# A change to a kernel

A Trainium2 kernel in Tile. Each change is traced through the code before it is run; then its result is given, and at the end why.

## The inputs

From the reference program:

~~~python
D_MODEL = 1024
BATCH = 1
SEQ = 512
DEPTH = 1
DEC_BATCH = 1
DEC_SEQ = 2048
PAST_LEN = 128
GRID_W = 64
D_MIX = D_MODEL
HEAD_DIM = 64
NA_HEADS = 4
NA_ROWS = 8
NA_COLS = 16
NA_WIDTH = NA_HEADS * HEAD_DIM
FN_GROUPS = 4
FN_GROUP_DIM = 64
FN_WIDTH = FN_GROUPS * FN_GROUP_DIM
MLA_HEADS = 4
MLA_Q_LORA = 256
MLA_KV_LORA = 128
MLA_NOPE = 64
MLA_ROPE = 32
MLA_V = 64
MLA_WIDTH = MLA_HEADS * MLA_V
MLA_Q_BLOCK = 128
ROPE_THETA = 10000.0
SGU_HEADS = 4
SGU_HEAD_DIM = 64
SGU_WIDTH = SGU_HEADS * SGU_HEAD_DIM
SGU_CHUNK = 128
D_IN = 3 * NA_WIDTH + FN_WIDTH + MLA_Q_LORA + MLA_KV_LORA + MLA_ROPE + 2 * SGU_WIDTH
D_FF = 2816
CONV_WIDTH = 3
ALPHA = (2 * DEPTH) ** 0.25
BETA = (8 * DEPTH) ** -0.25
LN_EPS = 1e-5
RMS_EPS = 1e-6
kernel_name = 'hymba_natten_fnet_mla_gmlp_encoder'
_drawn_inputs = setup_inputs
def setup_inputs(seed: int = 0) -> dict:
    key = jax.random.key(seed)
    ks = jax.random.split(key, 23)
    def nrm(k, shape, scale):
        return jax.random.normal(k, shape, jnp.float32) * scale
    L = DEPTH
    return {
        'x_prompt': nrm(ks[0], (BATCH, SEQ, D_MODEL), 1.0),
        'x_sample': nrm(ks[1], (DEC_BATCH, DEC_SEQ, D_MODEL), 1.0),
        'emb_ln_g': 1.0 + nrm(ks[2], (D_MODEL,), 0.05),
        'emb_ln_b': nrm(ks[3], (D_MODEL,), 0.02),
        'w_in': nrm(ks[4], (L, D_MODEL, D_IN), D_MODEL ** -0.5),
        'na_rpb': nrm(ks[5], (L, NA_HEADS, 2 * NA_ROWS - 1, 2 * NA_COLS - 1), 0.1),
        'mla_q_g': 1.0 + nrm(ks[6], (L, MLA_Q_LORA), 0.05),
        'w_uq': nrm(ks[7], (L, MLA_Q_LORA, MLA_HEADS, MLA_NOPE + MLA_ROPE), MLA_Q_LORA ** -0.5),
        'mla_kv_g': 1.0 + nrm(ks[8], (L, MLA_KV_LORA), 0.05),
        'w_ukv': nrm(ks[9], (L, MLA_KV_LORA, MLA_HEADS, MLA_NOPE + MLA_V), MLA_KV_LORA ** -0.5),
        'sgu_ln_g': 1.0 + nrm(ks[10], (L, SGU_WIDTH), 0.05),
        'sgu_ln_b': nrm(ks[11], (L, SGU_WIDTH), 0.02),
        'sgu_w': nrm(ks[12], (L, SGU_HEADS, SGU_CHUNK, SGU_CHUNK), SGU_CHUNK ** -0.5),
        'sgu_b': 1.0 + nrm(ks[13], (L, SGU_HEADS, SGU_CHUNK), 0.05),
        'w_out': nrm(ks[14], (L, D_MIX, D_MODEL), BETA * D_MIX ** -0.5),
        'ln1_g': 1.0 + nrm(ks[15], (L, D_MODEL), 0.05),
        'ln1_b': nrm(ks[16], (L, D_MODEL), 0.02),
        'w_up': nrm(ks[17], (L, D_MODEL, 2 * D_FF), D_MODEL ** -0.5),
        'conv_w': nrm(ks[18], (L, CONV_WIDTH, 2 * D_FF), 0.5),
        'conv_b': nrm(ks[19], (L, 2 * D_FF), 0.02),
        'w_down': nrm(ks[20], (L, D_FF, D_MODEL), BETA * D_FF ** -0.5),
        'ln2_g': 1.0 + nrm(ks[21], (L, D_MODEL), 0.05),
        'ln2_b': nrm(ks[22], (L, D_MODEL), 0.02),
    }
def setup_inputs(seed=0):
    import zlib
    import numpy as np
    out = dict(_drawn_inputs(seed))
    spreads = {}
    factors = {'emb_ln_b': 2.767,
     'na_rpb': 34.79,
     'mla_q_g': 8.0,
     'mla_kv_g': 8.0,
     'sgu_ln_g': 25.965,
     'sgu_ln_b': 45.545,
     'sgu_b': 18.979,
     'ln1_b': 2.792,
     'conv_b': 7.609,
     'ln2_b': 2.835}
    for name, (base, spread) in spreads.items():
        noise = np.random.default_rng([zlib.crc32(name.encode()), seed]).standard_normal(out[name].shape)
        drawn = base * np.exp(spread * noise) if base else spread * noise
        out[name] = __import__('jax').numpy.asarray(drawn.astype(out[name].dtype))
    for name, factor in factors.items():
        out[name] = (out[name] * factor).astype(out[name].dtype)
    return out
~~~

## The kernel

This version passes the check below. Parts that the changes do not touch are left out, as marked.

~~~python
import math
import numpy as np
import concourse.bass as bass
import concourse.tile as tile
from concourse import mybir
from concourse.masks import make_identity
F32 = mybir.dt.float32
F32R = mybir.dt.float32r
AF = mybir.ActivationFunctionType
ALU = mybir.AluOpType
AX = mybir.AxisListType
P = 128
D = 1024
KD = D // P
SEQS = ((0, 512), (1, 2048))
D_IN = 1952
D_FF = 2816
NF = D_FF // P
GRID_W = 64
ALPHA = 2.0 ** 0.25
LN_EPS = 1e-5
RMS_EPS = 1e-6
BIG = 1e30
RO = 5
RSZ = 800
NA_TYPES = {"A": (0, 384, 0), "B": (384, 512, -4), "C": (896, 384, -4), "P": (1280, 256, 0)}
NA_COLS = 1536
CW = (0, 8, 24, 32)
BLOCKS = ([(1, t) for t in range(5)], [(1, t) for t in range(5, 10)], [(1, t) for t in range(10, 15)],
          [(1, 15)] + [(0, t) for t in range(4)])
XW = 644
def shape_constants():
# ... lines 33 to 37 left out
    c["rope_c"] = np.tile(np.concatenate([cos.T, cos.T], axis=0), (4, 1))
    c["rope_s"] = np.tile(np.concatenate([-sin.T, sin.T], axis=0), (4, 1))
    def cs(a, b, n):
        k = (a * b) % n
        th = 2.0 * np.pi * k.astype(np.float64) / n
        return np.cos(th), np.sin(th)
    i64, i128 = np.arange(64), np.arange(128)
    C, S = cs(i64[:, None], i64[None, :], 64)
# ... lines 46 to 50 left out
    C, S = cs(i128[:, None], i128[None, :], 128)
    c["dft1"] = np.concatenate([C, -S, S, C], axis=1)
    for s, T in SEQS:
        B = T // P
        CB = P // B
        p = np.arange(P)
        C, S = cs((p % B)[:, None], i128[None, :], T)
        c[f"tw{s}"] = np.concatenate([C, C, S, -S], axis=1)
        C, S = cs(np.arange(B)[:, None], np.arange(B)[None, :], B)
# ... lines 60 to 68 left out
    for t, (q0, k0, rows) in {"A": (0, 0, 32), "B": (8, 4, 32), "C": (24, 20, 32), "P": (0, 0, 8)}.items():
# ... lines 70 to 81 left out
def bcast(ap, n):
    return bass.AP(ap.tensor, ap.offset, [list(ap.ap[0]), [0, n]] + [list(x) for x in ap.ap[1:]])
def rows(ap, n=P):
    return bass.AP(ap.tensor, ap.offset, [[0, n]] + [list(x) for x in ap.ap])
def weave(*gens):
    live = list(gens)
    while live:
        for g in list(live):
            if next(g, live) is live:
                live.remove(g)
class Builder:
    def __init__(self, tc, I, outs):
        self.tc, self.nc, self.I, self.outs = tc, tc.nc, I, outs
        self.uid = 0
    def t(self, pool, shape, tag, dt=F32, bufs=None):
        self.uid += 1
        kw = {} if bufs is None else {"bufs": bufs}
        return pool.tile(shape, dt, tag=tag, name=f"{tag}_{self.uid}", **kw)
    def load(self, out, in_):
        self.nc.sync.dma_start(out, in_)
    def store(self, out, in_):
        self.nc.sync.dma_start(out, in_)
    def hi(self, out, src, eng):
        nc = self.nc
        if eng == "act":
            nc.scalar.copy(out, src)
        elif eng == "dve":
            nc.vector.tensor_copy(out, src)
        else:
            nc.gpsimd.tensor_scalar(out, src, 1.0, 0.0, op0=ALU.mult, op1=ALU.add)
    def split(self, src, hi, lo, hi_eng="pool", lo_eng="pool"):
        nc = self.nc
        self.hi(hi, src, hi_eng)
        e = nc.gpsimd if lo_eng == "pool" else nc.vector
        e.tensor_tensor(lo, src, hi.bitcast(F32), op=ALU.subtract)
    def evac(self, ps, hi, lo):
        self.split(ps, hi, lo, "act", "dve")
    def mm3(self, ps, wh, wl, xh, xl, first, last):
        mm = self.nc.tensor.matmul
        mm(ps, wh, xh, start=first, stop=False)
        mm(ps, wh, xl, start=False, stop=False)
        mm(ps, wl, xh, start=False, stop=last)
    def rstd(self, small, out, var, eps, scale, tag):
        nc = self.nc
        s = self.t(small, list(out.shape), tag + "s")
        nc.scalar.activation(s, var, AF.Sqrt, bias=eps, scale=scale)
        nc.vector.reciprocal(out, s)
    def normalize(self, small, x, tag):
        nc = self.nc
        st = self.t(small, [P, 2, 6], tag + "st")
        for i in range(2):
            nc.vector.bn_stats(st[:, i], x[:, i * 512:(i + 1) * 512])
        mv = self.t(small, [P, 2], tag + "mv")
        nc.vector.bn_aggr(mv, st)
        r = self.t(small, [P, 1], tag + "r")
        self.rstd(small, r, mv[:, 1:2], self.eps_ln, 1.0, tag)
        nc.vector.tensor_scalar(x, x, mv[:, 0:1], r, op0=ALU.subtract, op1=ALU.mult)
    def affine(self, x, g, b, eng="pool"):
        e = self.nc.gpsimd if eng == "pool" else self.nc.vector
        e.tensor_tensor(x, x, g, op=ALU.mult)
        e.tensor_tensor(x, x, b, op=ALU.add)
    def build(self):
        tc, nc, I = self.tc, self.nc, self.I
        with tc.tile_pool(name="cst", bufs=1, reuse_waits="tile") as cst, tc.tile_pool(name="scr", bufs=1, space=bass.MemoryType.DRAM) as scr:
# ... lines 146 to 151 left out
            def const(v, tag):
                a = self.t(cst, [P, 1], tag)
                nc.vector.memset(a, v)
                return a
# ... lines 156 to 177 left out
            with tc.tile_pool(name="arena", bufs=1, reuse_waits="tile") as self.A:
                self.phase1()
                psum = tc.tile_pool(name="p2p", bufs=1, space=bass.MemoryType.PSUM, reuse_waits="tile")
                self.pp = pp = psum.__enter__()
                with tc.tile_pool(name="mps", bufs=2, reuse_waits="tile") as s1, \
                        tc.tile_pool(name="ffw", bufs=1, reuse_waits="tile") as w2, \
                        tc.tile_pool(name="ffs", bufs=2, reuse_waits="tile") as s2:
                    weave(self.mla_prep(s1), self.fourier(w2, s2))
                with tc.tile_pool(name="mls", bufs=2, reuse_waits="tile") as ms:
                    mla = self.mla(ms)
                    self.natten(mla)
                    wr = tc.tile_pool(name="wring", bufs=1, side="right", reuse_waits="tile")
                    self.wr = wr.__enter__()
                    pre = tc.tile_pool(name="pre", bufs=1, side="right", reuse_waits="tile")
# ... lines 192 to 194 left out
            with tc.tile_pool(name="p4x", bufs=1, reuse_waits="tile") as xp:
# ... lines 196 to 200 left out
            psum.__exit__(None, None, None)
    def a(self, i, shape, dt=F32):
        return self.t(self.A, shape, f"a{i}", dt)
    def phase1(self):
        tc, nc, I = self.tc, self.nc, self.I
        w_in = I["w_in"][0].rearrange("(k p) n -> p k n", p=P)
        with tc.tile_pool(name="p1w", bufs=1, reuse_waits="tile") as wp, tc.tile_pool(name="p1x", bufs=1, reuse_waits="tile") as xp, \
                tc.tile_pool(name="p1s", bufs=2, reuse_waits="tile") as sp, \
                tc.tile_pool(name="p1p", bufs=1, space=bass.MemoryType.PSUM, reuse_waits="tile") as pp:
# ... lines 210 to 215 left out
            def load_w(i):
                f, c0, n = min(i, 13), max(i - 13, 0) * P, 32 if i == 15 else P
                s0 = src_off[i]
                raw = self.t(xp, [P, KD, P], "uv", bufs=2)
                self.load(raw[:, :, :n], w_in[:, :, s0:s0 + n])
                self.split(raw[:, :, :n], wh[f][:, :, c0:c0 + n], wl[f][:, :, c0:c0 + n], "act", "dve" if i < 4 or i % 2 else "pool")
# ... lines 222 to 225 left out
            def sgu_consts():
                self.load(sg, rows(I["sgu_ln_g"][0]))
                self.load(sb, rows(I["sgu_ln_b"][0]))
                for h in range(4):
                    self.load(bsb[64 * (h % 2):64 * (h % 2) + 64, h // 2], rows(I["sgu_b"][0, h], 64))
                wraw = self.t(xp, [P, 4, P], "uv", bufs=2)
                self.load(wraw, I["sgu_w"][0].rearrange("h p q -> p h q"))
                ps = self.t(pp, [P, 4, P], "tr", bufs=2)
                for h in range(4):
                    nc.tensor.transpose(ps[:, h], wraw[:, h], self.ident)
                nc.scalar.copy(wsT, ps)
            def conv_consts():
                raw = self.t(xp, [2 * NF, 4, P], "uv", bufs=2)
                for i in range(3):
                    self.load(raw[:, i], I["conv_w"][0, i].rearrange("(f p) -> f p", p=P))
                self.load(raw[:, 3], I["conv_b"][0].rearrange("(f p) -> f p", p=P))
                ps = self.t(pp, [P, 4, 2 * NF], "tr", bufs=2)
                for i in range(4):
                    nc.tensor.transpose(ps[:, i], raw[:, i], self.ident[:2 * NF, :2 * NF])
                nc.scalar.copy(self.cc, ps)
# ... lines 246 to 262 left out
            def turn(b):
                xh, xl = [], []
                for k in range(KD):
                    ps = self.t(pp, [P, 512], "tr", bufs=2)
                    for t in range(4):
                        nc.tensor.transpose(ps[:, t * P:(t + 1) * P], xs[b][t][:, k * P:(k + 1) * P], self.ident)
                    xh.append(self.t(xp, [P, 512], "xTh", F32R, bufs=9))
                    xl.append(self.t(xp, [P, 512], "xTl", F32R, bufs=9))
                    self.evac(ps, xh[k], xl[k])
                xT[b] = xh, xl
# ... lines 273 to 361 left out
    def mla_prep(self, sp):
        tc, nc, I, pp = self.tc, self.nc, self.I, self.pp
# ... lines 364 to 366 left out
        def scaled(raw, g, hi, lo):
            nc.gpsimd.tensor_scalar(hi, raw, g, 0.0, op0=ALU.mult, op1=ALU.add)
            nc.vector.scalar_tensor_tensor(lo, raw, g, hi.bitcast(F32), op0=ALU.mult, op1=ALU.subtract)
        uq = I["w_uq"][0].rearrange("(k p) h e -> p k h e", p=P)
        wraw = self.a(11, [P, 3, 512])
        raw = wraw[:, 0:2]
# ... lines 373 to 392 left out
        for s, T in SEQS:
            for b in range(T // 512):
# ... lines 395 to 424 left out
                def qproj(m):
                    ps = self.t(pp, [P, 512], "s", bufs=3)
                    for k in range(2):
                        sl = slice(m * P, (m + 1) * P)
                        self.mm3(ps, uqh[:, k, sl], uql[:, k, sl], ch[:, k], cl[:, k], k == 0, k == 1)
                    return ps
# ... lines 431 to 463 left out
                nc.gpsimd.tensor_tensor(kro[:, :, 0:16], x1, cb, op=ALU.mult)
                nc.gpsimd.tensor_tensor(tmp[:, :, 0:16], x2, sn, op=ALU.mult)
                nc.gpsimd.tensor_tensor(kro[:, :, 16:32], x1, sn, op=ALU.mult)
                nc.gpsimd.tensor_tensor(tmp[:, :, 16:32], x2, cb, op=ALU.mult)
                nc.gpsimd.tensor_tensor(kro[:, :, 0:16], kro[:, :, 0:16], tmp[:, :, 0:16], op=ALU.subtract)
                nc.gpsimd.tensor_tensor(kro[:, :, 16:32], kro[:, :, 16:32], tmp[:, :, 16:32], op=ALU.add)
                ps = self.t(pp, [P, 512], "t", bufs=3)
                for t in range(4):
                    nc.tensor.transpose(ps[0:32, t * P:(t + 1) * P], kro[:, t], self.ident)
                q = self.t(sp, [P, 512], "q", bufs=3)
                nc.scalar.copy(q[0:32], ps[0:32])
                self.store(self.Kr[s][:, tsl], q[0:32])
                yield
    def natten(self, nxt):
        with self.tc.tile_pool(name="naw", bufs=1, reuse_waits="tile") as wp, self.tc.tile_pool(name="nas", bufs=2, reuse_waits="tile") as sp:
            self.natten_body(wp, sp, nxt)
    def natten_body(self, wp, sp, ahead):
        nc, I, pp = self.nc, self.I, self.pp
        rt = self.t(wp, [4, RSZ // 32, 32], "rt")
        nc.vector.memset(rt, 0.0)
        self.load(rt[:, RO:RO + 15, 0:31], I["na_rpb"][0])
        nc.vector.tensor_scalar(rt, rt, -1.0, None, op0=ALU.mult)
        self.store(self.R, rt.rearrange("h a b -> h (a b)"))
        zero = self.t(wp, [P, 512], "zero", F32R)
        nc.vector.memset(zero.bitcast(F32), 0.0)
        grid = lambda a: a.rearrange("p (r c) -> p r c", c=GRID_W)
        na_mask = I["na_mask"].rearrange("p (a b) -> p a b", a=3)
        CFG = [dict(T=512, nr=8, types="P", ch0=(0,), lo=1280, n=256, ilo=(0, 0), nrep=(1, 1)),
# ... lines 492 to 495 left out
        def raw(s, j, i):
            a = self.a((3, 4)[cnt["raw"] % 2], [P, CFG[s]["T"]])
            cnt["raw"] += 1
            self.load(a, self.z[s][2 * i + j])
            return a
        def prologue_qk(s, j, eng):
            T, nrt = CFG[s]["T"], len(CFG[s]["types"])
            qraw, kraw = raw(s, j, 0), raw(s, j, 1)
            ix = ((11, 12, 0, 1), (2, 5, 6, 7))[j]
            qh, ql = [self.a(x, [P, nrt, 4, P], F32R) for x in ix[:2]]
            kh, kl = [self.a(x, [P, T], F32R) for x in ix[2:]]
            for i in range(nrt):
                src = qraw.rearrange("p (i r c q) -> p i c r q", r=8, c=4, q=16)[:, i]
                dh, dl = [a[:, i].rearrange("p c (r q) -> p c r q", q=16)[:, :, ::-1, ::-1] for a in (qh, ql)]
                self.split(src, dh, dl, "act", "dve" if s == 0 or j == 0 else "pool")
            self.split(kraw, kh, kl, "act", eng)
            st["qk", s, j] = (qh, ql, kh, kl)
            st["v", s, j] = raw(s, j, 2)
        def prologue_v(s, j, c):
# ... lines 515 to 522 left out
            for k0 in range(0, nch, 4):
                n = min(4, nch - k0)
                ps = self.t(pp, [P, 4, 2, 64], "t", bufs=3)
                for k in range(n):
                    kk = k0 + k
                    nc.tensor.transpose(ps[:, k].rearrange("p h d -> p (h d)"), vc[:, kk * P:(kk + 1) * P], self.ident)
                ksl = slice(k0, k0 + n)
                nc.scalar.copy(vr[:, ksl, :, 0], ps[:, :n])
                nc.vector.tensor_tensor(vr[:, ksl, :, 1], ps[:, :n], vp[:, ksl, :, 0], op=ALU.subtract)
            st["vr", s, j, c] = vr
        def table(s, j, c, hh):
            C = CFG[s]
# ... lines 535 to 544 left out
            for ty in sorted(set(C["types"])):
                off, n, ro = NA_TYPES[ty]
                a0 = h * RSZ + (RO + ro) * 32 - 8 * ct
                self.load(tbl[:, off - lo_c:off - lo_c + n],
                          bass.AP(self.R.tensor, self.R.offset + a0, [[32, 8], [1, 16], [1, n]]))
            (nc.gpsimd if s else nc.vector).tensor_tensor(tbl, tbl, st["mask"], op=ALU.add)
            st["tbl", s, h, ct] = tbl
        def scores(u):
            s, j, c, hh, i = u
            C = CFG[s]
            h, ct = 2 * j + hh, (0, 1, 1, 2)[c]
            hs = slice(64 * hh, 64 * hh + 64)
            qh, ql, kh, kl = st["qk", s, j]
            off, n, _ = NA_TYPES[C["types"][i]]
            off -= C["lo"]
            c0 = C["ch0"][i]
            ps = self.t(pp, [P, 512], "s", bufs=3)
            ksl = [grid(a)[hs, 4 * c0:4 * c0 + n // 32, CW[c]:CW[c] + 32] for a in (kh, kl)]
            self.mm3(ps[:, :n], qh[hs, i, c], ql[hs, i, c], ksl[0], ksl[1], True, True)
            E = self.t(sp, [P, 512], "E", bufs=5)
            m = self.t(sp, [P, 1], "nam", bufs=6)
            nc.vector.tensor_tensor_reduce(E[:, :n], ps[:, :n], st["tbl", s, h, ct][:, off:off + n], 1.0, self.high,
                                           op0=ALU.add, op1=ALU.min, accum_out=m)
            sm = self.t(sp, [P, 1], "nasm", bufs=6)
            nc.scalar.activation(E[:, :n], E[:, :n], AF.Exp, bias=m, scale=-1.0, accum_out=sm)
            r = self.t(sp, [P, 1], "nar", bufs=6)
            nc.vector.reciprocal(r, sm)
            nc.gpsimd.tensor_scalar(E[:, :n], E[:, :n], r, 0.0, op0=ALU.mult, op1=ALU.add)
            st["E", u] = E
        def flip(u):
            s, j, c, hh, i = u
            C = CFG[s]
# ... lines 577 to 581 left out
            E = st.pop(("E", u))
# ... lines 583 to 589 left out
        def values(s, j, c, hh):
            C = CFG[s]
            nrt, nch = len(C["types"]), C["nr"] // 4
            ph, pl = st.pop(("p", s, j, c, hh))
            vr = st["vr", s, j, c]
            v = lambda k: vr[:, k, hh].rearrange("p a d -> p (a d)")
            po = self.t(pp, [P, 512], "o", bufs=2)
            if nrt > 1:
                nc.tensor.matmul(po, v(0), zero, start=True, stop=False)
            for k in range(nch):
                w = C["nrep"][k] * P
                a0 = k * 256 + C["ilo"][k] * P
                osl = po[:, C["ilo"][k] * P:C["ilo"][k] * P + w]
                nc.tensor.matmul(osl, v(k), ph[:, a0:a0 + w], start=k == 0 and nrt == 1, stop=False)
                nc.tensor.matmul(osl, v(k), pl[:, a0:a0 + w], start=False, stop=k == nch - 1)
            if c == 0 and hh == 0:
                st["oT"] = self.t(sp, [P, C["T"]], "oT", bufs=1)
            nn = nrt * P
            hs, ho = slice(64 * hh, 64 * hh + 64), slice(64 - 64 * hh, 128 - 64 * hh)
            hb = self.t(sp, [P, 512], "hb", bufs=1)
            nc.scalar.copy(hb[hs, :nn], po[ho, :nn])
            dst = st["oT"].rearrange("p (r c q) -> p r c q", c=4, q=16)[hs, :, c]
            nc.vector.tensor_tensor(dst, po[hs, :nn].rearrange("p (r q) -> p r q", q=16),
                                    hb[hs, :nn].rearrange("p (r q) -> p r q", q=16), op=ALU.add)
            if c == 3 and hh == 1:
                self.store(self.mix[s][P * j:P * j + P], st["oT"])
        groups = [(s, j, c, hh) for s in range(2) for j in range(2) for c in range(4) for hh in range(2)]
        LAG = 3
        pend = []
        units = [g + (i,) for g in groups for i in range(len(CFG[g[0]]["types"]))]
        prologue_qk(0, 0, "dve")
        prologue_v(0, 0, 0)
        table(0, 0, 0, 0)
        for x in range(len(units) + LAG + 1):
            if x < len(units):
                u = units[x]
                s, j, c, hh, i = u
                if i == 0:
                    gi = groups.index(u[:4])
                    nxt = groups[gi + 1] if gi + 1 < len(groups) else None
                    if nxt:
                        if nxt[3] == 0 and nxt[2] > 0:
                            prologue_v(*nxt[:3])
                        if nxt[2] == 0 and nxt[3] == 0:
                            prologue_v(*nxt[:3])
                        table(*nxt)
                    if c == 1 and hh == 0 and (s, j) != (1, 1):
                        nj = (0, 1) if (s, j) == (0, 0) else (1, 0) if (s, j) == (0, 1) else (1, 1)
                        st["want"] = nj
                    if c == 3 and hh == 0 and (s, j) != (1, 1):
                        prologue_qk(*st["want"], "pool")
                scores(u)
                if x == len(units) - 12:
                    next(ahead)
            if pend and pend[0][0] <= x:
                values(*pend.pop(0)[1])
            y = x - LAG
            if 0 <= y < len(units):
                flip(units[y])
                s, j, c, hh, i = units[y]
                if i == len(CFG[s]["types"]) - 1:
                    pend.append((x + 1, (s, j, c, hh)))
        for p in pend:
            values(*p[1])
    def fourier(self, wp, sp):
        tc, nc, I, pp = self.tc, self.nc, self.I, self.pp
        def table(name, n):
            raw = self.t(wp, [P, n], "raw_" + name[:4])
            self.load(raw, I[name])
            hi = self.t(wp, [P, n], "h_" + name, F32R)
            lo = self.t(wp, [P, n], "l_" + name, F32R)
            self.split(raw, hi, lo)
            return hi, lo
        d0 = table("dft0", 256)
        d1 = table("dft1", 512)
        d2 = [table(f"dft2{s}", 256) for s, _ in SEQS]
        for s, T in SEQS:
            B = T // P
            CB = P // B
            tw = self.t(wp, [P, 512], "tw", bufs=2)
            self.load(tw, I[f"tw{s}"])
            for j in range(2):
# ... lines 672 to 675 left out
                for i in range(0, T, 512):
                    self.split(f[:, i:i + 512], fh[:, i:i + 512], fl[:, i:i + 512], "act", "pool")
                zh = self.t(sp, [P, 256, B], "zh", F32R, bufs=1)
                zl = self.t(sp, [P, 256, B], "zl", F32R, bufs=1)
                fv = [a.rearrange("p (t b) -> p t b", b=B) for a in (fh, fl)]
                for b in range(0, B, 2):
                    ps = self.t(pp, [P, 2, 256], "s", bufs=3)
                    for i in range(2):
                        lh, ll = fv[0][:, :, b + i], fv[1][:, :, b + i]
                        nc.tensor.matmul(ps[:, i], lh, d0[0], start=True, stop=False)
                        nc.tensor.matmul(ps[:, i], lh, d0[1], start=False, stop=False)
                        nc.tensor.matmul(ps[:, i], ll, d0[0], start=False, stop=True)
                    oh, ol = [a[:, :, b:b + 2].rearrange("p x t -> p t x") for a in (zh, zl)]
                    self.evac(ps, oh, ol)
                zv = [a.rearrange("p (g r c) b -> p g r (c b)", g=2, r=2) for a in (zh, zl)]
                nct = 64 // CB
                for q4 in range(2 * nct // 4):
                    Yh = self.t(sp, [P, 4, 2, P], "Yh", F32R)
                    Yl = self.t(sp, [P, 4, 2, P], "Yl", F32R)
                    for q2 in range(2):
                        ps = self.t(pp, [P, 2, 2, P], "t", bufs=3)
                        for q in range(2):
                            x = q4 * 4 + q2 * 2 + q
                            g, ct = x // nct, x % nct
                            o = ps[:, q].rearrange("p r k -> p (r k)")
                            for ri in range(2):
                                zsl = [a[:, g, ri, ct * P:(ct + 1) * P] for a in zv]
                                dsl = [a[:, ri * 256:(ri + 1) * 256] for a in d1]
                                self.mm3(o, zsl[0], zsl[1], dsl[0], dsl[1], ri == 0, ri == 1)
                        A = self.t(sp, [P, 2, 2, P], "A", bufs=2)
                        Bm = self.t(sp, [P, 2, 2, P], "Bm", bufs=2)
                        ta = tw[:, 0:256].rearrange("p (r k) -> p r k", r=2)
                        tb = tw[:, 256:512].rearrange("p (r k) -> p r k", r=2)
                        nc.vector.tensor_tensor(A, ps, bcast(ta, 2), op=ALU.mult)
                        nc.vector.tensor_tensor(Bm, ps[:, :, ::-1], bcast(tb, 2), op=ALU.mult)
                        (nc.gpsimd if s == 1 and j == 1 else nc.vector).tensor_tensor(A, A, Bm, op=ALU.add)
                        qs = slice(2 * q2, 2 * q2 + 2)
                        nc.scalar.copy(Yh[:, qs], A)
                        nc.vector.tensor_tensor(Yl[:, qs], A, Yh[:, qs].bitcast(F32), op=ALU.subtract)
                    po = self.t(pp, [P, 4, P], "o", bufs=2)
                    for ri in range(2):
                        dsl = [a[:, ri * P:(ri + 1) * P] for a in d2[s]]
                        self.mm3(po, dsl[0], dsl[1], Yh[:, :, ri], Yl[:, :, ri], ri == 0, ri == 1)
                    ob = self.t(sp, [P, 4, P], "ob")
                    nc.scalar.copy(ob, po)
                    m = self.mix[s]
                    x0 = j * 2 * nct + q4 * 4
                    self.store(bass.AP(m.tensor, m.offset + (256 + x0 * CB) * T, [[P, P], [CB * T, 4], [1, P]]), ob)
                    yield
    def mla(self, sp):
        nc, pp = self.nc, self.pp
        QG = 256
        units = [(s, h, g, q) for s, T in SEQS[::-1] for h in range(4) for g in range(T // QG) for q in range(2)]
        K, V, Q, E, PT, PO = {}, {}, {}, {}, {}, {}
        nk = lambda s: SEQS[s][1] // 512
        cnt = {"K": 0, "V": 0, "E": 0, "PT": 0}
        ring = {"K": (11, 12, 0), "V": (1, 9), "E": (3, 4, 8), "PT": (10, 2, 5, 6, 7)}
        def slot(name, shape, dt):
            r = ring[name]
            i = r[cnt[name] % len(r)]
            cnt[name] += 1
            return self.a(i, shape, dt)
        def load_k(s, h, c):
            csl = slice(c * 512, c * 512 + 512)
            raw = self.t(sp, [P, 512], "raw", bufs=3)
            self.load(raw[0:64], self.K[s][h // 2, 64 * (h % 2):64 * (h % 2) + 64, csl])
            self.load(raw[64:96], self.Kr[s][:, csl])
            if c % 2 == 0:
                K[s, h] = K.get((s, h), []) + [slot("K", [96, 2, min(2, nk(s)), 512], F32R)]
            k = K[s, h][c // 2][:, :, c % 2]
            self.split(raw[0:96], k[:, 0], k[:, 1], "act", "dve" if h == 0 else "pool")
            K[s, h, c] = k
        def load_v(s, h):
            n = nk(s)
            v = slot("V", [P, 4 * n, 2, 64], F32R)
            for c in range(n):
                raw = self.t(sp, [P, 4, 64], "raw", bufs=3)
                self.load(raw, self.V[s][c * 512:c * 512 + 512, 64 * h:64 * h + 64].rearrange("(t p) e -> p t e", p=P))
                t4 = slice(4 * c, 4 * c + 4)
                self.split(raw, v[:, t4, 0], v[:, t4, 1], "act", "pool")
            V[s, h] = v
        def load_q(s, h, g):
            gsl = slice(g * QG, g * QG + QG)
            raw = self.t(sp, [P, QG], "raw", bufs=3)
            self.load(raw[0:64], self.Q[s][h // 2, 64 * (h % 2):64 * (h % 2) + 64, gsl])
            self.load(raw[64:96], self.Q[s][2, 32 * h:32 * h + 32, gsl])
            q = self.t(sp, [96, 2, QG], "Q", F32R, bufs=3)
            self.split(raw[0:96], q[:, 0], q[:, 1])
            Q[s, h, g] = q
        def scores(u, c):
            s, h, g, q = u
            if c == 0:
                E[u] = (slot("E", [P, 512 * nk(s)], F32), self.t(sp, [P, nk(s)], "m4", bufs=3))
            e, m4 = E[u]
            qsl = slice(q * P, (q + 1) * P)
            qt, kt = Q[s, h, g], K[s, h, c]
            ps = self.t(pp, [P, 512], "s", bufs=3)
            self.mm3(ps, qt[:, 0, qsl], qt[:, 1, qsl], kt[:, 0], kt[:, 1], True, True)
            nc.vector.tensor_scalar(e[:, c * 512:c * 512 + 512], ps, 1.0, self.low, op0=ALU.mult, op1=ALU.max,
                                    accum_out=m4[:, c:c + 1])
        def softmax(u):
            s, h, g, q = u
            e, m = E[u]
            rq = self.rq[s][:, g * (QG // P) + q:g * (QG // P) + q + 1]
            if nk(s) > 1:
                m = self.t(sp, [P, 1], "mm", bufs=3)
                nc.vector.tensor_reduce(m, E[u][1], axis=AX.X, op=ALU.max)
            nm = self.t(sp, [P, 1], "mnm", bufs=3)
            nc.vector.tensor_scalar(nm, m, rq, -1.0, op0=ALU.mult, op1=ALU.mult)
            sm = self.t(sp, [P, 1], "msm", bufs=3)
            nc.scalar.activation(e, e, AF.Exp, bias=nm, scale=rq, accum_out=sm)
            r = self.t(sp, [P, 1], "mrc", bufs=3)
            nc.vector.reciprocal(r, sm)
            nc.gpsimd.tensor_scalar(e, e, r, 0.0, op0=ALU.mult, op1=ALU.add)
        def turn(u, c):
            s, h, g, q = u
            if q == 0:
                pt2 = slot("PT", [P, 2, 4, QG], F32R)
                PT[s, h, g, c] = [pt2[:, 0], pt2[:, 1]]
            e = E[u][0]
            ph, pl = [x[:, :, q * P:(q + 1) * P] for x in PT[s, h, g, c]]
            pt = self.t(pp, [P, 4, P], "t", bufs=3)
            for k in range(4):
                kk = c * 4 + k
                nc.tensor.transpose(pt[:, k], e[:, kk * P:(kk + 1) * P], self.ident)
            if c == 0 and nk(s) > 1 and q == 0:
                pf = self.t(sp, [P, 4, P], "pf", bufs=1)
                nc.scalar.copy(pf, pt)
                self.split(pf, ph, pl)
            else:
                self.evac(pt, ph, pl)
        def values(grp, c):
            s, h, g = grp
            n = nk(s)
            if c == 0:
                PO[grp] = self.t(pp, [P, QG], "o", bufs=2)
            ph, pl = PT.pop((s, h, g, c))
            for k in range(4):
                v = V[s, h][:, 4 * c + k].rearrange("p a d -> p (a d)")
                nc.tensor.matmul(PO[grp], v, ph[:, k], start=c == 0 and k == 0, stop=False)
                nc.tensor.matmul(PO[grp], v, pl[:, k], start=False, stop=c == n - 1 and k == 3)
        def finish(grp):
            s, h, g = grp
            po = PO.pop(grp)
            hb = self.t(sp, [64, QG], "mhb", bufs=1)
            nc.scalar.copy(hb, po[64:128])
            o = self.t(sp, [64, QG], "om", bufs=1)
            nc.vector.tensor_tensor(o, po[0:64], hb, op=ALU.add)
            self.store(self.mix[s][512 + 64 * h:512 + 64 * h + 64, g * QG:g * QG + QG], o)
        LAG = 2
        N = len(units)
        seen = set()
        def once(f, *a):
            if (f, a) not in seen:
                seen.add((f, a))
                f(*a)
        for c in range(4):
# ... lines 833 to 836 left out
        for x in range(N + LAG + 1):
            a = units[x] if x < N else None
            b = units[x - LAG] if 0 <= x - LAG < N else None
            p = units[x - LAG - 1][:3] if x > LAG and x - LAG <= N and units[x - LAG - 1][3] == 1 else None
            if a:
                s, h, g, q = a
                for c in range(nk(s)):
                    once(load_k, s, h, c)
                once(load_q, s, h, g)
                if q == 1:
                    n = units[x + 1] if x + 1 < N else None
                    if n:
                        once(load_q, *n[:3])
                if (g, q) == (0, 1):
                    once(load_v, s, h)
                    n = (s, h + 1) if h < 3 else (s - 1, 0)
                    if n[0] >= 0:
                        for c in range(min(2, nk(n[0]))):
                            once(load_k, *n, c)
                if s == 1 and h == 2 and (g, q) == (0, 0):
                    self.load_wout()
            for c in range(4):
                if a and c < nk(a[0]):
                    scores(a, c)
                if b and c < nk(b[0]):
                    turn(b, c)
                if p and c < nk(p[0]):
                    values(p, c)
            if a:
                softmax(a)
            if p:
                finish(p)
            yield
    def wtile(self):
        return self.t(self.wr, [P, KD, P], "w", F32R, bufs=16)
    def wload(self, src, hi_eng="act", lo_eng="pool"):
        raw = self.t(self.wr, [P, KD, P], "wraw", bufs=2)
        self.load(raw, src)
        hi, lo = self.wtile(), self.wtile()
        self.split(raw, hi, lo, hi_eng, lo_eng)
        return hi, lo
    def load_wout(self):
        wo = self.I["w_out"][0].rearrange("(k p) (a n) -> p k a n", p=P, a=KD)
        self.wout = [self.wload(wo[:, k], "act", "pool") for k in range(KD)]
    def outproj(self, xp):
        tc, nc, I, pp = self.tc, self.nc, self.I, self.pp
        flat = lambda a: a.rearrange("p k n -> p (k n)")
        with tc.tile_pool(name="p3", bufs=2, reuse_waits="tile") as sp:
            g_bc = self.t(sp, [P, D], "ln1g", bufs=1)
            b_bc = self.t(sp, [P, D], "ln1b", bufs=1)
            self.load(g_bc, rows(I["ln1_g"][0]))
            self.load(b_bc, rows(I["ln1_b"][0]))
            wout = self.wout
            for s, T in SEQS[::-1]:
                mix = self.mix[s].rearrange("(k p) t -> p k t", p=P)
                for t in range(T // P):
                    tl = slice(t * P, (t + 1) * P)
                    early = s == 1 and t < 1
                    raw = self.t(self.wr, [P, KD, P], "wraw", bufs=2) if early else self.t(sp, [P, KD, P], "mraw", bufs=2)
                    self.load(raw, mix[:, :, tl])
                    mh, ml = [self.t(self.pre if early else sp, [P, KD, P], x, F32R) for x in ("mh", "ml")]
                    self.split(raw, mh, ml, "act", "dve")
                    if (s, t) in BLOCKS[0]:
                        x = self.t(xp, [P, D], "acc", bufs=10)
                        self.x2sb[s, t] = x
                    else:
                        x = self.t(sp, [P, D], "x", bufs=2)
                    self.load(x, self.y1[s][tl])
                    for nn in range(2):
                        ps = self.t(pp, [P, 512], "t", bufs=3)
                        nsl = slice(nn * 512, nn * 512 + 512)
                        for k in range(KD):
                            a, b = [flat(w)[:, nsl] for w in wout[k]]
                            nc.tensor.matmul(ps, mh[:, k], a, start=k == 0, stop=False)
                            nc.tensor.matmul(ps, mh[:, k], b, start=False, stop=False)
                            nc.tensor.matmul(ps, ml[:, k], a, start=False, stop=k == KD - 1)
                        nc.vector.scalar_tensor_tensor(x[:, nsl], x[:, nsl], ALPHA, ps, op0=ALU.mult, op1=ALU.add)
                    self.normalize(sp, x, "ln1")
                    self.affine(x, g_bc, b_bc)
                    self.store(self.x2[s][tl], x)
                    if (s, t) == BLOCKS[1][1]:
                        self.prologue(xp, 0)
    def ffn_consts(self, xp):
        self.x2sb, self.ready = {}, {}
        xh = self.t(xp, [P, KD, XW], "xh", F32R)
        xl = self.t(xp, [P, KD, XW], "xl", F32R)
        self.fc = (xh, xl)
    def prologue(self, xp, bi):
        nc, pp = self.nc, self.pp
        xh, xl = self.fc
        def edge(c, s, row):
            if row < 0 or row >= SEQS[s][1]:
                for x in (xh, xl):
                    nc.gpsimd.memset(x[:, :, c:c + 1].bitcast(F32), 0.0)
                return
            e = self.t(xp, [P, KD, 1], "edge", bufs=2)
            nc.sync.dma_start(e[:, :, 0], self.x2[s][row].rearrange("(k p) -> p k", p=P), allow_slow_non_contiguous=True)
            self.split(e, xh[:, :, c:c + 1], xl[:, :, c:c + 1])
        tiles = BLOCKS[bi]
        col, acc = {}, {}
        c = 0
        for i, (s, t) in enumerate(tiles):
            if i == 0 or tiles[i - 1][0] != s:
                edge(c, s, t * P - 1)
                c += 1
            x = self.x2sb.get((s, t))
            if x is None:
                x = self.t(xp, [P, D], "acc", bufs=10)
                self.load(x, self.x2[s][t * P:(t + 1) * P])
            acc[s, t] = x
            col[s, t] = c
            for k4 in range(2):
                ps = self.t(pp, [P, 4, P], "o", bufs=2)
                for k in range(4):
                    kk = k4 * 4 + k
                    nc.tensor.transpose(ps[:, k], x[:, kk * P:(kk + 1) * P], self.ident)
                sl = (slice(None), slice(k4 * 4, k4 * 4 + 4), slice(c, c + P))
                self.evac(ps, xh[sl], xl[sl])
            c += P
        s, t = tiles[-1]
        edge(c, s, (t + 1) * P)
        c += 1
        w = c + c % 2
        if w > c:
            edge(c, 0, -1)
        self.ready[bi] = (col, acc, c - 2, w)
    def ffn(self, xp):
        nc, I, pp = self.nc, self.I, self.pp
        flat = lambda a: a.rearrange("p k n -> p (k n)")
        wup = I["w_up"][0].rearrange("(k p) n -> p k n", p=P)
        wdn = I["w_down"][0].rearrange("(f p) (a n) -> p f a n", p=P, a=KD)
        xh, xl = self.fc
        cw, cb = self.cc, self.cc[:, 3]
        def epilogue(st, x, last, i):
            s, t = st
            self.normalize(sp, x, "ln2")
            nc.gpsimd.tensor_tensor(x, x, g_bc, op=ALU.mult)
            nc.vector.tensor_tensor(x, x, b_bc, op=ALU.add)
            self.store(self.outs[s][0, t * P:(t + 1) * P], x)
        sp_cm = self.tc.tile_pool(name="p4s", bufs=2, reuse_waits="tile")
        sp = sp_cm.__enter__()
        g_bc = self.t(sp, [P, D], "ln2g", bufs=1)
        b_bc = self.t(sp, [P, D], "ln2b", bufs=1)
        self.load(g_bc, rows(I["ln2_g"][0]))
        self.load(b_bc, rows(I["ln2_b"][0]))
        groups = [list(range(f, f + 2)) for f in range(0, 18, 2)] + [list(range(18, 22))]
        for bi, tiles in enumerate(BLOCKS):
            last = bi == len(BLOCKS) - 1
            col, acc, n, w = self.ready[bi]
            half = (w // 2 + 1) // 2 * 2
            chunks = [(0, half), (half, w - half)]
            for fs in groups:
                gs = []
                for f in fs:
                    cc = []
                    for part in range(2):
# ... lines 993 to 995 left out
                        for c0, cn in chunks:
                            ps = self.t(pp, [P, 512], "s", bufs=3)
                            for k in range(KD):
                                self.mm3(ps[:, :cn], uh[:, k], ul[:, k], xh[:, k, c0:c0 + cn], xl[:, k, c0:c0 + cn], k == 0, k == KD - 1)
                            nc.scalar.copy(hb[:, c0:c0 + cn], ps[:, :cn])
                        c = self.t(sp, [P, XW], f"c{part}")
                        nc.vector.tensor_scalar(c[:, :n], hb[:, 0:n], cw[:, 0, ft:ft + 1], cb[:, ft:ft + 1], op0=ALU.mult, op1=ALU.add)
                        nc.vector.scalar_tensor_tensor(c[:, :n], hb[:, 1:n + 1], cw[:, 1, ft:ft + 1], c[:, :n], op0=ALU.mult, op1=ALU.add)
                        nc.vector.scalar_tensor_tensor(c[:, :n], hb[:, 2:n + 2], cw[:, 2, ft:ft + 1], c[:, :n], op0=ALU.mult, op1=ALU.add)
                        cc.append(c)
                    nc.scalar.activation(cc[0][:, :n], cc[0][:, :n], AF.Gelu_apprx_tanh)
                    nc.vector.tensor_tensor(cc[0][:, :n], cc[0][:, :n], cc[1][:, :n], op=ALU.mult)
                    gh = self.t(sp, [P, XW], "gh", F32R, bufs=5)
                    gl = self.t(sp, [P, XW], "gl", F32R, bufs=5)
                    nc.scalar.copy(gh[:, :n], cc[0][:, :n])
                    nc.vector.tensor_tensor(gl[:, :n], cc[0][:, :n], gh[:, :n].bitcast(F32), op=ALU.subtract)
                    dh, dl = self.wload(wdn[:, f])
                    gs.append((gh, gl, flat(dh), flat(dl)))
                if fs is groups[-1] and not last:
                    self.prologue(xp, bi + 1)
                for st in tiles:
                    o = col[st] - 1
                    x = acc[st]
                    tl = slice(o, o + P)
                    for nn in range(2):
                        nsl = slice(nn * 512, nn * 512 + 512)
                        ps = self.t(pp, [P, 512], "t", bufs=3)
                        for a, (gh, gl, dh, dl) in enumerate(gs):
                            nc.tensor.matmul(ps, gh[:, tl], dh[:, nsl], start=a == 0, stop=False)
                            nc.tensor.matmul(ps, gh[:, tl], dl[:, nsl], start=False, stop=False)
                            nc.tensor.matmul(ps, gl[:, tl], dh[:, nsl], start=False, stop=a == len(gs) - 1)
                        if fs[0] == 0:
                            nc.vector.scalar_tensor_tensor(x[:, nsl], x[:, nsl], ALPHA, ps, op0=ALU.mult, op1=ALU.add)
                        else:
                            nc.vector.tensor_tensor(x[:, nsl], x[:, nsl], ps, op=ALU.add)
            for i, st in enumerate(tiles):
                epilogue(st, acc[st], last, i)
        sp_cm.__exit__(None, None, None)
_INS = ['x_prompt', 'x_sample', 'emb_ln_g', 'emb_ln_b', 'w_in', 'na_rpb', 'mla_q_g', 'w_uq', 'mla_kv_g', 'w_ukv',
        'sgu_ln_g', 'sgu_ln_b', 'sgu_w', 'sgu_b', 'w_out', 'ln1_g', 'ln1_b', 'w_up', 'conv_w', 'conv_b', 'w_down',
        'ln2_g', 'ln2_b']
_OUTS = [((1, 512, 1024), 'float32'), ((1, 2048, 1024), 'float32')]
def kernel(**inputs):
    import concourse.bacc as _bacc
    from concourse.bass_utils import run_bass_kernel_spmd as _run
    nc = _bacc.Bacc("TRN2", target_bir_lowering=False, num_devices=1)
    arrays, I, outs = {}, {}, []
    host = {name: np.ascontiguousarray(inputs[name]) for name in _INS}
    host.update(shape_constants())
    for name, a in host.items():
        arrays[f"in_{name}_dram"] = a
        I[name] = nc.dram_tensor(f"in_{name}_dram", a.shape, mybir.dt.from_np(a.dtype), kind="ExternalInput").ap()
    for i, (shape, dtype) in enumerate(_OUTS):
        outs.append(nc.dram_tensor(f"out_{i}_dram", shape, mybir.dt.from_np(np.dtype(dtype)), kind="ExternalOutput").ap())
    with tile.TileContext(nc, schedule_with_timeline_sim=True) as tc:
        Builder(tc, I, outs).build()
    r = _run(nc, [arrays], core_ids=[0])
    return tuple(r.results[0][f"out_{i}_dram"] for i in range(len(_OUTS)))
~~~

## The check

Each version is built for the chip and then run in the instruction-level simulator with its race detector on. The run must end, and the outputs must be finite and agree with the reference within bounds. A version can fail by a data race, a semaphore race, a deadlock, NaN or inf, wrong values, a read of memory that it has not written, or a refusal by the build. The simulator fills memory that was never written with NaN and refuses most reads of bytes that still belong to an earlier tile. Tile gives a tile its slot at its first write; tiles of one tag take their slots in the order in which the code first writes them, while other ready work may be reordered; a deadlock over slots is found when the kernel is built.

## Change 1, to the kernel above

~~~diff
--- before.py
+++ after.py
@@ -729,9 +729,10 @@
         K, V, Q, E, PT, PO = {}, {}, {}, {}, {}, {}
         nk = lambda s: SEQS[s][1] // 512
         cnt = {"K": 0, "V": 0, "E": 0, "PT": 0}
-        ring = {"K": (11, 12, 0), "V": (1, 9), "E": (3, 4, 8), "PT": (10, 2, 5, 6, 7)}
-        def slot(name, shape, dt):
-            r = ring[name]
+        rings = ({"K": (0, 1), "V": (9, 8), "E": (3, 4), "PT": (2, 5, 6, 7)},
+                 {"K": (11, 12, 0), "V": (1, 9), "E": (3, 4, 8), "PT": (10, 2, 5, 6, 7)})
+        def slot(s, name, shape, dt):
+            r = rings[s][name]
             i = r[cnt[name] % len(r)]
             cnt[name] += 1
             return self.a(i, shape, dt)
@@ -741,13 +742,13 @@
             self.load(raw[0:64], self.K[s][h // 2, 64 * (h % 2):64 * (h % 2) + 64, csl])
             self.load(raw[64:96], self.Kr[s][:, csl])
             if c % 2 == 0:
-                K[s, h] = K.get((s, h), []) + [slot("K", [96, 2, min(2, nk(s)), 512], F32R)]
+                K[s, h] = K.get((s, h), []) + [slot(s, "K", [96, 2, min(2, nk(s)), 512], F32R)]
             k = K[s, h][c // 2][:, :, c % 2]
             self.split(raw[0:96], k[:, 0], k[:, 1], "act", "dve" if h == 0 else "pool")
             K[s, h, c] = k
         def load_v(s, h):
             n = nk(s)
-            v = slot("V", [P, 4 * n, 2, 64], F32R)
+            v = slot(s, "V", [P, 4 * n, 2, 64], F32R)
             for c in range(n):
                 raw = self.t(sp, [P, 4, 64], "raw", bufs=3)
                 self.load(raw, self.V[s][c * 512:c * 512 + 512, 64 * h:64 * h + 64].rearrange("(t p) e -> p t e", p=P))
@@ -765,7 +766,7 @@
         def scores(u, c):
             s, h, g, q = u
             if c == 0:
-                E[u] = (slot("E", [P, 512 * nk(s)], F32), self.t(sp, [P, nk(s)], "m4", bufs=3))
+                E[u] = (slot(s, "E", [P, 512 * nk(s)], F32), self.t(sp, [P, nk(s)], "m4", bufs=3))
             e, m4 = E[u]
             qsl = slice(q * P, (q + 1) * P)
             qt, kt = Q[s, h, g], K[s, h, c]
@@ -790,7 +791,7 @@
         def turn(u, c):
             s, h, g, q = u
             if q == 0:
-                pt2 = slot("PT", [P, 2, 4, QG], F32R)
+                pt2 = slot(s, "PT", [P, 2, 4, QG], F32R)
                 PT[s, h, g, c] = [pt2[:, 0], pt2[:, 1]]
             e = E[u][0]
             ph, pl = [x[:, :, q * P:(q + 1) * P] for x in PT[s, h, g, c]]
@@ -882,10 +883,6 @@
         tc, nc, I, pp = self.tc, self.nc, self.I, self.pp
         flat = lambda a: a.rearrange("p k n -> p (k n)")
         with tc.tile_pool(name="p3", bufs=2, reuse_waits="tile") as sp:
-            g_bc = self.t(sp, [P, D], "ln1g", bufs=1)
-            b_bc = self.t(sp, [P, D], "ln1b", bufs=1)
-            self.load(g_bc, rows(I["ln1_g"][0]))
-            self.load(b_bc, rows(I["ln1_b"][0]))
             wout = self.wout
             for s, T in SEQS[::-1]:
                 mix = self.mix[s].rearrange("(k p) t -> p k t", p=P)
@@ -902,6 +899,12 @@
                     else:
                         x = self.t(sp, [P, D], "x", bufs=2)
                     self.load(x, self.y1[s][tl])
+                    if early:
+                        g_bc = self.t(sp, [P, D], "ln1g", bufs=1)
+                        b_bc = self.t(sp, [P, D], "ln1b", bufs=1)
+                    elif (s, t) == (1, 1):
+                        self.load(g_bc, rows(I["ln1_g"][0]))
+                        self.load(b_bc, rows(I["ln1_b"][0]))
                     for nn in range(2):
                         ps = self.t(pp, [P, 512], "t", bufs=3)
                         nsl = slice(nn * 512, nn * 512 + 512)
~~~

### Trace

1. Hunks in order.
   - `ring` becomes `rings`, a pair indexed by `s`. Entry 1 equals the old ring. Entry 0, for the 512-token sequence, is K (0,1), V (9,8), E (3,4), PT (2,5,6,7). `slot` takes `s`; `cnt` stays shared.
   - `load_k`, `load_v`, `scores` and `turn` pass `s`; shapes are unchanged. Arena tags a0..a9 are touched.
   - `outproj`: the tiles and loads of `g_bc`, `b_bc` (tags ln1g, ln1b) leave the head of the pool.
   - Inside the token-tile loop, `if early:` makes the two tiles and `elif (s, t) == (1, 1):` issues the two loads.

2. Names and sizes of the rings. All four `slot` calls carry `s`, which is bound in each function. The s=0 tiles are small: K is [96,2,1,512], 4 KiB per partition; V is [P,4,2,64], 2 KiB; E is 2 KiB; PT is [P,2,4,256], 8 KiB. Tags 2, 5, 6, 7 already carry PT tiles of that same shape. Tags 0, 1, 9, 3, 4, 8 already carry s=1 K, V and E tiles of 8 KiB. No tag grows.

3. Sequence s=1 runs first (`SEQS[::-1]`) with the old ring, so its part is unchanged. At the change to s=0 the counts are as follows. K: two tiles per head, 8 taken, so K[0,0] takes index 0, tag a0. V: 4 taken, so V[0,0] takes a9. E: 4·8·2 = 64 units, so unit 64 takes a3. PT: 32 groups times 4 = 128, so the first s=0 PT takes a2.

4. Does K[0,0] on a0 meet a live tile? The s=1 K tiles 5, 6, 7 sit on a0, a11, a12; tile 5 belongs to head 2. The prefetch comes at head 3's `(g, q) == (0, 1)`, after all of head 2's scores in program order. K[0,1] on a1 follows V[1,2], whose values were traced earlier still. K[0,2] on a0 is loaded during head 1, after head 0's scores. These waits point backwards only.

5. Does V[0,0] on a9 meet a live tile? V[1,3] was V number 3, on a9. `load_v(0, 0)` is written at x=65; the last `values` of (1,3) come at x=66, since unit 63 is reached at x − LAG − 1 = 63. So V[0,0]'s first write, the ACT copy in `split`, waits for matmuls written later. Can those matmuls wait on it? They need PT of (1,3,7), which needs E of units 62 and 63, whose K, Q and V are all loaded. The blocked load keeps one of three "raw" buffers, and nothing on that path needs "raw". With other ready work free to move ahead, no cycle is shown.

6. E, first s=0 units. Unit 63 is E number 63, 63 mod 3 = 0, tag a3; unit 64 also takes a3. `turn` of 63 comes at x=65, after `scores` of 64. The DVE write of E[64] therefore waits for transposes written later. Those need E[63], a "t" bank and a PT tile; none comes from unit 64. Unit 64 keeps one of three "s" banks. In the steady state with two slots, unit x shares a tag with x−2, and `scores(a, c)` stands before `turn(b, c)` of x−2 in the same trip. The transposes again depend only on the finished softmax of x−2. This costs overlap and may order things tightly, but the edge does not close into a loop.

7. PT, first s=0 group. Tiles 126 and 127 of s=1 are on a2 and a5 (126 mod 5 = 1, 127 mod 5 = 2). `turn(64, 0)` at x=66 wants a2 before `values(p, 2)` of the same trip has been written. That matmul waits for PT of (1,3,7) and an "o" bank, not for unit 64's evacuation. The held "t" bank is one of three. Afterwards tags 2, 5, 6, 7 rotate with a tile living about three trips against a reuse distance of four groups, which leaves room. V[0,1] on a8 follows E[62], long turned.

8. Now the moved loads. The loop starts `for s, T in SEQS[::-1]`, so (s, t) = (1, 0) is the first trip. `early = s == 1 and t < 1` is True there. The branch makes `g_bc` and `b_bc` and writes nothing; being `if`/`elif`, the load branch is not taken. Is anything else filling ln1g before use? The only writers of these tiles in the printed code are `self.load(g_bc, rows(I["ln1_g"][0]))` and its companion, both under `(s, t) == (1, 1)`.

9. What does trip (1, 0) read? After the two `nn` halves and `self.normalize(sp, x, "ln1")`, the unconditional `self.affine(x, g_bc, b_bc)` runs `tensor_tensor(x, x, g, op=ALU.mult)` on GpSimd, then the add with `b`. Both read all [128, 1024] of tiles with no earlier write in program order. Can the load of trip 1 be moved ahead of this read? It is written after it, so dependency tracking sees write-after-read and orders the load behind the reader. Scheduling freedom does not rescue the order.

10. Consequence. The p3 pool opens on memory that was never written or last held other tiles, and `g_bc` has no first write before the read. The bytes are either NaN fill or another tile's data. Were the read let through, x of (1, 0) would become NaN, stored to `self.x2` and kept as an FFN accumulator, and would reach output 1. Trips (1, 1) onwards read after the loads and are sound.

11. Legality of the rest: the two loads keep their operands and queue; `g_bc` is bound before (1, 1). Left-out lines 833 to 836 and the body of `natten`'s flip do not write ln1g.

12. Weighing. The ring change lengthens waits across the sequence switch but shows no closed cycle; a slot deadlock there is possible only if the builder does not reorder. The read of `g_bc` and `b_bc` at (1, 0) before their only write is certain on every schedule. The forecast is a refusal of a read of never-written or foreign bytes, with NaN or a build-time complaint about the unplaced tile as the lesser alternatives.

Verdict before the run: it reads memory that it has not written, or goes out of bounds (chance of passing: 3 in 100).

### Result

The version read memory that it had not written, or went out of bounds.

~~~text
RuntimeError: Attempt to read data for sbuf tensor ln1g_3008_13605 (id: 1936) accessed memory that's potentially conflicting with
  - a10_2818_12939 (line 99, 
~~~

## Trying a fix

Step 9 found it, step 10 allowing for foreign bytes: `ln1g_3008_13605` (id 1936) is `g_bc`, unwritten in trip (1, 0), and its bytes last held arena tile `a10_2818_12939`. Line 99 belongs to that earlier tile; the message is cut there. `b_bc` has the same slip.

~~~diff
--- before.py
+++ after.py
@@ -903,5 +903,4 @@
                         g_bc = self.t(sp, [P, D], "ln1g", bufs=1)
                         b_bc = self.t(sp, [P, D], "ln1b", bufs=1)
-                    elif (s, t) == (1, 1):
                         self.load(g_bc, rows(I["ln1_g"][0]))
                         self.load(b_bc, rows(I["ln1_b"][0]))
~~~

Both loads join the `if early:` branch, which runs once at (1, 0), after the load of `x` and before `self.affine`. They become the first writes, so they take the slots and wait for a10. No tile or byte is added. The failing version was built and simulated this far, so the rings closed no deadlock; the remaining risk is a slot order changed by the earlier loads, or a later fault not yet reached. Chance of passing: 90 in 100.

The patched version passed the check.

The run confirms that loading `g_bc` and `b_bc` in trip (1, 0) closes the fault; the patched version was not run on a chip. The patch gives up the delay to (1, 1), but in the code the loads still stand after that of `x`. The `rings` hunks ran only with the rest.

## Why change 1 failed

The rule comes from the check's text: the simulator refuses most reads of bytes that still belong to an earlier tile, and making a tile takes nothing over; its first write does. Before the change, the two loads at the head of the pool came ahead of every trip.

A chip would be harmed too (not run): by the code's order, row tile (1, 0) would be scaled and shifted by leftover bytes, stored to `self.x2` and carried to output 1.

The trace in hindsight. The forecast was right. Steps 8 and 9 decided it. Step 10 goes too far in "x of (1, 0) would become NaN": the message names an earlier tile, so the product could as well be finite and wrong; the same step had just allowed "another tile's data". The slot deadlock that step 12 left possible did not occur: the failing version got past the build to a simulated read, and the patched version keeps `rings` unchanged and passed. Step 11 rested partly on lines that are not printed: 833 to 836, and most of the body of `flip`; it did not need them, since `g_bc` and `b_bc` are local to `outproj`, which is printed whole.

To carry over. When a load is moved from ahead of a loop into a branch of it, run the trips by hand from the first and check that the branch holding the load is taken before the first read that is reached; making the tile writes nothing.
